# A change to a kernel

A Trainium2 kernel in raw Bass. Each change is traced through the code before it is run; then its result is given, and at the end why.

## The inputs

From the reference program:

~~~python
D_MODEL = 1024
BATCH = 1
SEQ = 512
DEPTH = 1
DEC_BATCH = 8
DEC_SEQ = 4
PAST_LEN = 4096
PAGE_SIZE = 128
MIX_WIDTH = D_MODEL
POOL_WIDTH = MIX_WIDTH // 2
POOL_WINDOWS = (2, 4, 8, 16)
POOL_GROUPS = len(POOL_WINDOWS)
POOL_GROUP_DIM = POOL_WIDTH // POOL_GROUPS
POOL_BUF = max(POOL_WINDOWS) - 1
SGU_WIDTH = MIX_WIDTH - POOL_WIDTH
SGU_HEADS = 4
SGU_HEAD_DIM = SGU_WIDTH // SGU_HEADS
CHUNK = 128
IN_WIDTH = POOL_WIDTH + 2 * SGU_WIDTH
N_EXPERTS = 32
TOP_K = 4
D_FF = D_MODEL
SWIGLU_LIMIT = 7.0
SWIGLU_ALPHA = 1.702
MOE_BLOCK = 128
PLE_DIM = 256
RMS_EPS = 1e-6
LN_EPS = 1e-5
kernel_name = "hybrid_pool_sgu_moe_decoder_step"
_drawn_inputs = setup_inputs
def setup_inputs(seed: int = 0) -> dict:
    key = jax.random.key(seed)
    ks = jax.random.split(key, 32)
    f32 = jnp.float32
    nrm = lambda k, shape, scale: jax.random.normal(k, shape, f32) * scale
    return {
        "x_prompt": nrm(ks[0], (BATCH, SEQ, D_MODEL), 1.0),
        "x_sample": nrm(ks[1], (DEC_BATCH, DEC_SEQ, D_MODEL), 1.0),
        "state_pool": nrm(ks[2], (DEPTH, DEC_BATCH, POOL_BUF, POOL_WIDTH), 1.0),
        "p_prompt": nrm(ks[3], (DEPTH, BATCH, SEQ, PLE_DIM), 1.0),
        "p_sample": nrm(ks[4], (DEPTH, DEC_BATCH, DEC_SEQ, PLE_DIM), 1.0),
        "norm_mix": 1.0 + nrm(ks[5], (DEPTH, D_MODEL), 0.01),
        "w_in": nrm(ks[6], (DEPTH, D_MODEL, IN_WIDTH), D_MODEL ** -0.5),
        "w_pool": nrm(ks[7], (DEPTH, POOL_GROUPS, POOL_GROUP_DIM, POOL_GROUP_DIM), POOL_GROUP_DIM ** -0.5),
        "pool_scale": 1.0 + nrm(ks[8], (DEPTH, POOL_GROUPS, POOL_GROUP_DIM), 0.1),
        "sgu_ln_g": 1.0 + nrm(ks[9], (DEPTH, SGU_HEADS, SGU_HEAD_DIM), 0.01),
        "sgu_ln_b": nrm(ks[10], (DEPTH, SGU_HEADS, SGU_HEAD_DIM), 0.01),
        "sgu_w": nrm(ks[11], (DEPTH, SGU_HEADS, CHUNK, CHUNK), CHUNK ** -0.5),
        "sgu_b": 1.0 + nrm(ks[12], (DEPTH, SGU_HEADS, CHUNK), 0.1),
        "w_out": nrm(ks[13], (DEPTH, MIX_WIDTH, D_MODEL), MIX_WIDTH ** -0.5),
        "norm_ffn": 1.0 + nrm(ks[14], (DEPTH, D_MODEL), 0.01),
        "w_router": nrm(ks[15], (DEPTH, D_MODEL, N_EXPERTS), D_MODEL ** -0.5),
        "b_router": nrm(ks[16], (DEPTH, N_EXPERTS), 0.01),
        "w_up": nrm(ks[17], (DEPTH, N_EXPERTS, D_MODEL, 2 * D_FF), D_MODEL ** -0.5),
        "b_up": nrm(ks[18], (DEPTH, N_EXPERTS, 2 * D_FF), 0.01),
        "w_down": nrm(ks[19], (DEPTH, N_EXPERTS, D_FF, D_MODEL), D_FF ** -0.5),
        "b_down": nrm(ks[20], (DEPTH, N_EXPERTS, D_MODEL), 0.01),
        "w_ple_gate": nrm(ks[21], (DEPTH, D_MODEL, D_MODEL), D_MODEL ** -0.5),
        "w_ple_proj": nrm(ks[22], (DEPTH, PLE_DIM, D_MODEL), PLE_DIM ** -0.5),
        "norm_final": 1.0 + nrm(ks[23], (D_MODEL,), 0.01),
    }
def setup_inputs(seed=0):
    import zlib
    import numpy as np
    out = dict(_drawn_inputs(seed))
    spreads = {}
    factors = {'sgu_ln_g': 19.588,
     'sgu_ln_b': 65.024,
     'b_up': 8.0,
     'b_down': 59.875,
     'norm_final': 194.799,
     'norm_mix': 2.748,
     'norm_ffn': 10.959,
     'b_router': 8.0}
    for name, (base, spread) in spreads.items():
        noise = np.random.default_rng([zlib.crc32(name.encode()), seed]).standard_normal(out[name].shape)
        drawn = base * np.exp(spread * noise) if base else spread * noise
        out[name] = __import__('jax').numpy.asarray(drawn.astype(out[name].dtype))
    for name, factor in factors.items():
        out[name] = (out[name] * factor).astype(out[name].dtype)
    return out
~~~

## The kernel

This version passes the check below. Parts that the changes do not touch are left out, as marked.

~~~python
from contextlib import ExitStack
import concourse.bass as bass
from concourse import mybir
F32 = mybir.dt.float32
F32R = mybir.dt.float32r
I32 = mybir.dt.int32
U32 = mybir.dt.uint32
ALU = mybir.AluOpType
ACT = mybir.ActivationFunctionType
AX = mybir.AxisListType
P = 128
RING = 6
SPLIT = 3
UP_CHUNKS = 8
# ... lines 15 to 18 left out
def build(nc, x_prompt, x_sample, state_pool, p_prompt, p_sample, norm_mix, w_in, w_pool, pool_scale,
# ... lines 20 to 22 left out
    SEQ, D = x_prompt.shape[1:]
    DB, DS = x_sample.shape[:2]
    NS = DB * DS
    T = SEQ + NS
    TT = SEQ // P + 1
    LAST = TT - 1
    NT = [P] * LAST + [NS]
# ... lines 30 to 35 stand in the diff
    SG = (IN - PW) // 2
    E = w_router.shape[2]
    FF = w_down.shape[2]
    TOPK = 4
# ... lines 40 to 43 left out
    LEAD = 16
    SB = LEAD + DS
    EXT = LEAD + SEQ + DB * SB
    NORM_EPS, LN_EPS = 1e-6, 1e-5
    LIMIT, ALPHA = 7.0, 1.702
    xn_dram = nc.dram_tensor("xn_rows", [T, D], F32, kind="Internal").ap()
    y4_dram = nc.dram_tensor("expert_rows", [T * TOPK, D], F32, kind="Internal").ap()
    up_dram = w_up.rearrange("a e (c p) n -> (a e c) p n", p=P)
    dn_dram = w_down.rearrange("a e (c j p) n -> (a e c) p j n", p=P, j=2)
    ctx = ExitStack()
    with ctx:
        def sb(name, shape, dt=F32, scope=ctx):
            return scope.enter_context(nc.sbuf_tensor(name, shape, dt))
        def sem(name):
            return ctx.enter_context(nc.semaphore(name))
        ident = sb("ident", [P, P])
        resid = sb("resid", [P, TT, D])
# ... lines 61 to 73 left out
        over_i = sb("over_i", [P, 1], I32)
# ... lines 75 to 80 stand in the diff
        with ExitStack() as s:
            bias_hl = sb("bias_hl", [P, 2 * FF + D], F32R, scope=s)
# ... lines 83 to 91 left out
        gates = sb("gates", [P, TT, 4, E])
# ... lines 93 to 99 stand in the diff
        with ExitStack() as s:
# ... lines 101 to 113 left out
        with ExitStack() as s:
            w_u_hi = sb("w_u_hi", [P, KD, SG], F32R, scope=s)
            w_z_lo = sb("w_z_lo", [P, KD, PW], F32R, scope=s)
            w_u_lo = sb("w_u_lo", [P, KD, SG], F32R, scope=s)
        with ExitStack() as s:
# ... lines 119 to 141 stand in the diff
                sumB = sb("sumB", [P, EXT], scope=s2)
                diff = sb("diff", [P, T], scope=s2)
                gated = sb("gated", [P, T], scope=s2)
# ... lines 145 to 156 left out
            chosen = sb("chosen", [P, TT, TOPK, E], scope=s)
# ... lines 158 to 163 stand in the diff
            scaleT = sb("scaleT", [P, G], scope=s)
            same_seq = sb("same_seq", [P, DB, DS], scope=s)
            block_w = sb("block_w", [P, G, NS], scope=s)
            rep = sb("rep", [P, NS], scope=s)
# ... lines 168 to 173 stand in the diff
            mean_var = sb("mean_var", [P, TT, G, 2], scope=s)
# ... lines 175 to 179 left out
            sq2 = sb("sq2", [P, TT], scope=s)
            var2 = sb("var2", [P, TT], scope=s)
            rstd2 = sb("rstd2", [P, TT], scope=s)
            w_router_sb = sb("w_router_sb", [P, KD, E], scope=s)
# ... lines 184 to 186 left out
            before = sb("before", [P, P], scope=s)
# ... lines 188 to 206 left out
            w_hi = sb("w_hi", [P, SPLIT, 2 * FF], F32R, scope=s)
            w_lo = sb("w_lo", [P, SPLIT, 2 * FF], F32R, scope=s)
# ... lines 209 to 222 left out
        with ExitStack() as s:
# ... lines 224 to 230 left out
            gate_hi = [sb(f"gate_hi{i}", [P, 2, D], F32R, scope=s) for i in range(2)]
# ... lines 232 to 237 left out
        w_z_hi = (w_z_hi0, w_z_hi1)
# ... lines 239 to 245 stand in the diff
        ps = ctx.enter_context(nc.psum_tensor("ps", [P, 8, 512], F32))
        START = [("xT", 0), ("xT", 1), ("v", 0), ("xT", 2), ("v", 1), ("xT", 3), ("v", 2), ("xT", 4), ("misc", 0), ("v", 3),
                 ("blockw", 0), ("v", 4)]
# ... lines 249 to 256 stand in the diff
            EMPTIED[name] = sum(w == who for _, w in JOBS[:n + 1])
        s_job = sem("job_filled")
        s_emptied = {"A": sem("job_emptied_act"), "V": sem("job_emptied_dve")}
        def bank(name, b=0):
            return ps[:, 2 * (JOB[name] % 4) + b, :]
# ... lines 262 to 264 left out
        h2_banks = ps[:, 4:6, :]
        logits_bank = ps[:, 6, :]
        rank_bank = ps[:, 7, :]
        count_cols = ps[:, 6, 2 * E:3 * E]
# ... lines 269 to 274 stand in the diff
        def job_free(pe, name):
            n = JOB[name]
            if n >= 4:
                old, who = JOBS[n - 4]
                pe.wait_ge(s_emptied[who], EMPTIED[old])
        def job_filled(eng, name):
            eng.wait_ge(s_job, JOB[name] + 1)
        ld = {n: sem("ld_" + n) for n in (
# ... lines 283 to 287 left out
        s_sq = sem("squares_summed")
# ... lines 289 to 301 left out
        s_mix = sem("mix_written")
        s_xrow = [sem(f"xn_rows_stored_{t}") for t in range(TT)]
        s_top = sem("tops")
        s_exp = sem("exps")
        s_mask = sem("masks")
        s_route = sem("routing_ready")
        s_bias_hi = sem("bias_hi")
        s_bias = sem("bias_table")
        s_out = sem("outputs_stored")
        ring = [sem(f"raw_landed_{i}") for i in range(RING)]
        s_hi = sem("chunk_hi")
# ... lines 313 to 318 stand in the diff
        s_h2d = sem("h2T_copied")
        s_lgp = sem("logits_summed")
# ... lines 321 to 372 left out
        s_ghi = sem("gate_weights_hi")
# ... lines 374 to 412 left out
        def _(sp):
# ... lines 414 to 436 left out
            load(sgu_bias[:].rearrange("p h i -> p (h i)"), sgu_b.rearrange("a h i -> (a h i)").partition_broadcast(P), "small")
# ... lines 438 to 444 stand in the diff
            w_out_v = w_out.rearrange("a (i k p) n -> p (a i) k n", p=P, k=KD // 2)
            sp.wait_ge(s_job, JOB[("z", G - 1)] + 1)
            load(w_out_a[:], w_out_v[:, 0], "w_out")
            sp.wait_ge(s_job, JOB[("u", G - 1)] + 1)
            load(w_out_b[:, 0:KD // 4, :], w_out_v[:, 1, 0:KD // 4, :], "w_out2")
# ... lines 450 to 457 stand in the diff
                        wait_lo(sp, J, s - RING)
                    return
                lo = sp.to_reg(J * STEP_CHUNKS + (s - RING + 1))
# ... lines 461 to 471 stand in the diff
                for c in range(UP_CHUNKS):
# ... lines 473 to 494 stand in the diff
            with sp.Fori(0, E - 1) as J:
# ... lines 496 to 505 left out
            for c in range(DN_CHUNKS):
                load_dn(n_over + (E - 1), UP_CHUNKS + c, e_dn, c)
            J = n_over + (E - 1)
# ... lines 509 to 515 stand in the diff
                if i >= YB:
                    sp.wait_ge(s_comb, i - YB + 1)
                for h in range(2):
                    sp.dma_start(YK[i % YB][0:NT[t], 2 * h:2 * h + 2, :].rearrange("p k d -> p (k d)"),
                                 y4[t * P:t * P + NT[t], h * 2 * D:(h + 1) * 2 * D]).then_inc(s_yk[i % YB][h], 16)
                if i == 1:
                    sp.dma_start(gain_f[:], norm_final.partition_broadcast(P)).then_inc(ld["gain_f"], 16)
            for i, t in enumerate(TORD):
                sp.wait_ge(s_orow, i + 1)
                dst = y_prompt[0, t * P:(t + 1) * P, :] if t < LAST else y_sample.rearrange("b s d -> (b s) d")
                if i < LAST:
                    sp.dma_start(dst, out_rows[0:NT[t], i % 2, :]).then_inc(s_ost[i % 2], 16)
                else:
                    sp.dma_start(dst[:, 0:512], out_rows[0:NT[t], i % 2, 0:512]).then_inc(s_ost[i % 2], 16)
                    sp.wait_ge(s_orow_b, 1)
# ... lines 531 to 537 stand in the diff
# ... lines 538 to 606 left out
            pool.wait_ge(s_job, JOB[("u", G - 1)] + 1)
            pool.memset(x_rows[:], 0.0).then_inc(s_xzero, 1)
            pool.wait_ge(s_xzero, 1)
            pool.wait_ge(s_sum, G)
            pool.memset(bias_hl[2 * E:P, 0:2 * FF].bitcast(F32), 0.0).then_inc(s_bias, 1)
            pool.wait_ge(s_bias, 1)
            pool.memset(bias_hl[3 * E:P, 2 * FF:].bitcast(F32), 0.0).then_inc(s_bias, 1)
            pool.wait_ge(s_bias, 2)
            pool.wait_ge(s_sum, G)
            for t in range(TT):
                pool.wait_ge(s_var, TT + t + 1)
                pool.tensor_tensor(rstd2[:, t:t + 1], var2[:, t:t + 1], half_neg[:, 0:1], ALU.pow).then_inc(s_rstd, 1)
            last_token = pool.to_reg(T - 1)
# ... lines 620 to 660 left out
        def _(act):
# ... lines 662 to 703 left out
            for g in range(G):
# ... lines 705 to 710 left out
                act.activation(ext[:, g, LEAD + SEQ:].rearrange("p (b s) -> p b s", b=DB)[:, :, LEAD:],
                               new.rearrange("p (b s) -> p b s", b=DB), ACT.Copy).then_inc(s_emptied["A"], 1)
            job_filled(act, ("newpool", 0))
# ... lines 714 to 740 stand in the diff
                act.activation(bias_hl[0:3 * E, 2 * FF:], bias_raw[0:3 * E, 2 * FF:], ACT.Copy).then_inc(s_bias_hi, 1)
            def exponentials(t):
# ... lines 743 to 757 stand in the diff
            act.activation(pT[:, :, 0:SEQ], ps[:, 0:KP, :], ACT.Copy).then_inc(s_pTd, 1)
            act.wait_ge(s_pTp, 2)
            act.activation(pT[:, :, SEQ:T], ps[:, 3, 0:KP * NS].rearrange("p (k n) -> p k n", n=NS), ACT.Copy).then_inc(s_pTd, 1)
            def hi_part(J, s):
                wait_landed(act, J, s)
# ... lines 763 to 769 stand in the diff
            act.wait_ge(s_outp, TT)
            act.wait_ge(s_lgp, TT)
# ... lines 772 to 818 left out
# ... lines 819 to 825 stand in the diff
# ... lines 826 to 890 left out
        def _(pe):
# ... lines 892 to 950 left out
            def project(name, w_hi_of, w_lo, g):
                job_free(pe, name)
                cols = slice(g * P, (g + 1) * P)
                for k in range(KD):
                    for b in range(2):
                        half = slice(b * HT, (b + 1) * HT)
                        pe.matmul(bank(name, b)[:, 0:HT], w_hi_of(k)[:, cols], xTh[:, k, half], start=(k == 0), stop=False,
                                  skip_group_check=True)
                        pe.matmul(bank(name, b)[:, 0:HT], w_lo[:, k, cols], xTh[:, k, half], start=False, stop=False,
                                  skip_group_check=True)
                for k in range(KD):
                    for b in range(2):
                        half = slice(b * HT, (b + 1) * HT)
                        mm = pe.matmul(bank(name, b)[:, 0:HT], w_hi_of(k)[:, cols], xTl[:, k, half], start=False,
                                       stop=(k == KD - 1), skip_group_check=True)
                mm.then_inc(s_job, 1)
# ... lines 967 to 978 left out
            mm.then_inc(s_job, 1)
# ... lines 980 to 992 stand in the diff
                pe.wait_ge(s_emptied["V"], EMPTIED[("blockw", 0)])
                for t in range(LAST):
# ... lines 995 to 1027 stand in the diff
                    mm = pe.transpose(h2_banks[:, k // 4, (k % 4) * P:(k % 4 + 1) * P], resid[:, t, k * P:(k + 1) * P], ident[:])
# ... lines 1029 to 1041 stand in the diff
                if t > 0:
                    pe.wait_ge(s_rkd, t)
                    pe.wait_ge(s_mask, t)
                for i in range(t):
                    pe.matmul(rank_bank[:, 0:E], ones_r[:], mask[:, i, :], start=(i == 0), stop=False)
                pe.wait_ge(s_mask, t + 1)
                pe.matmul(rank_bank[:, 0:E], before_r[0:n, :], mask[0:n, t, :], start=(t == 0), stop=True).then_inc(s_rkp, 1)
            def slots(t):
# ... lines 1050 to 1052 left out
                for k in range(TOPK):
                    mm = pe.matmul(slot_cols, picks[:, k, t, :], chosen_row[:, t, k, :], start=(t == 0 and k == 0),
# ... lines 1055 to 1071 stand in the diff
                for k in range(KP):
# ... lines 1073 to 1171 left out
            def step(J, first=False, over=False):
# ... lines 1173 to 1183 left out
                for c in range(DN_CHUNKS):
# ... lines 1185 to 1189 left out
                    if c > 0:
                        dn_lo(J, 2 * UP_CHUNKS + c - 1, c - 1)
                    else:
                        up_lo(J, 2 * UP_CHUNKS - 1, UP_CHUNKS - 1)
                        x_transposes(J + 2)
            pe.wait_ge(s_bias, 4)
            pe.wait_ge(s_sld, 1)
            pe.wait_ge(s_ple0d, 1)
            up_bias(0)
            x_transposes(0)
# ... lines 1200 to 1297 left out
        def _(dve):
# ... lines 1299 to 1345 left out
            def difference(g):
# ... lines 1347 to 1355 left out
                dve.scalar_tensor_tensor(out=diff[:, SEQ:T].rearrange("p (b s) -> p b s", b=DB),
                                         in0=new(sumA[:, LEAD + SEQ:]), scalar=w, in1=new(ext[:, g, LEAD + SEQ:]),
                                         op0=ALU.mult, op1=ALU.subtract).then_inc(s_diff, 1)
# ... lines 1359 to 1367 stand in the diff
                for h in range(G):
                    v = v_sb[0:n, t, h * P:(h + 1) * P]
                    ins = dve.tensor_scalar(v, v, mean_var[0:n, t, h, 0:1], ln_rstd[0:n, t, h:h + 1], ALU.subtract, ALU.mult)
                link(ins)
# ... lines 1372 to 1382 stand in the diff
                dve.tensor_tensor(gated[:, SEQ:].rearrange("p (b s) -> p b s", b=DB),
# ... lines 1384 to 1391 stand in the diff
            layernorm_apply(0)
# ... lines 1393 to 1405 left out
            dve.tensor_copy(scaleT[:], bank(name, 1)[:, G * n:G * n + G]).then_inc(s_emptied["V"], 1)
# ... lines 1407 to 1425 left out
            dve.tensor_tensor(w_u_lo[:], w_u_sb[:], w_u_hi[:].bitcast(F32), ALU.subtract).then_inc(s_wul, 1)
            layernorm_stats(4)
            layernorm_apply(4)
            dve.wait_ge(ld["small"], 16)
# ... lines 1430 to 1438 stand in the diff
                dve.scalar_tensor_tensor(out=logits[:, t, :], in0=logits_bank[:, 0:E], scalar=rstd2[:, t:t + 1], in1=b_router_sb[:],
                                         op0=ALU.mult, op1=ALU.add).then_inc(s_lgd, 1)
# ... lines 1441 to 1454 left out
            def ranks(t):
                dve.wait_ge(s_rkp, t + 1)
                dve.tensor_tensor(route_tmp[:, t], chosen[:, t],
                                  rank_bank[:, 0:E].rearrange("p (o e) -> p o e", o=1).to_broadcast([P, TOPK, E]),
                                  ALU.mult).then_inc(s_rkd, 1)
                dve.wait_ge(s_rkd, t + 1)
                link(dve.tensor_reduce(pos[:, t, :], route_tmp[:, t], AX.X, ALU.add))
                dve.tensor_tensor(picks[:, :, t, :], slot_iota[:].rearrange("p (o n) -> p o n", o=1).to_broadcast([P, TOPK, P]),
                                  pos[:, t, :].rearrange("p (k o) -> p k o", o=1).to_broadcast([P, TOPK, P]),
                                  ALU.is_equal).then_inc(s_picks, 1)
            dve.wait_ge(ld["gain2"], 16)
            dve.wait_ge(s_const, 11)
            dve.wait_ge(ld["router"], 32)
            dve.tensor_tensor(w_router_sb[:], w_router_sb[:], gain2T[:].rearrange("p (k o) -> p k o", o=1).to_broadcast([P, KD, E]),
                              ALU.mult).then_inc(s_wr, 1)
# ... lines 1470 to 1475 stand in the diff
                dve.wait_ge(s_outp, i + 1)
# ... lines 1477 to 1480 left out
                if i > 0:
                    ranks(i - 1)
# ... lines 1483 to 1503 stand in the diff
            def per_expert(a):
# ... lines 1505 to 1580 left out
            def activation(u):
                dve.wait_ge(s_gs, u + 1)
                dve.wait_ge(s_lin, u + 1)
                dve.scalar_tensor_tensor(out=lin[:], in0=lin[:], scalar=1.0, in1=glu[:], op0=ALU.add,
                                         op1=ALU.mult).then_inc(s_act, 1)
# ... lines 1586 to 1661 left out
            def b_down_add(j):
# ... lines 1663 to 1665 left out
                dve.tensor_tensor(resid[0:n, t, :], resid[0:n, t, :], pair(BD_BANK[j])[0:n].rearrange("p a n -> p (a n)"),
# ... lines 1667 to 1673 stand in the diff
# ... lines 1674 to 1781 left out
~~~

## The check

Each version is built for the chip and then run in the instruction-level simulator with its race detector on. The run must end, and the outputs must be finite and agree with the reference within bounds. A version can fail by a data race, a semaphore race, a deadlock, NaN or inf, wrong values, a read of memory that it has not written, or a refusal by the build. The simulator fills memory that was never written with NaN and refuses most reads of bytes that still belong to an earlier tile. The race detector takes semaphore waits and drains, with what follows from them, as order. Queue order serves between TensorE's matmuls and transposes, except in the row-tile case below; on another engine it does not order a compute instruction's write after an earlier compute instruction's read, whatever the distance. It also counts as data races, when nothing orders them, two engines on one PSUM bank and 32-partition quadrant, reads included; two matmuls from different row tiles of one tiling mode into one bank and quadrant; and two Pool instructions in which different Q7 cores both read or both write the same 16 partitions, the cores being counted from each operand's start partition. A wait on an engine's compute instruction covers its earlier compute instructions. Most reads of SBUF or PSUM bytes last written under another tensor's name are refused, padding included.

## Change 1, to the kernel above

~~~diff
--- before.py
+++ after.py
@@ -30,6 +30,7 @@
     PW = state_pool.shape[3]
     PB = state_pool.shape[2]
     G = PW // P
+    LASTG = G - 1
     WINDOWS = (2, 4, 8, 16)
     KD = D // P
     IN = w_in.shape[2]
@@ -75,6 +76,8 @@
         cur_expert = sb("cur_expert", [P, 1])
         bias_row = sb("bias_row", [P, 1])
         half_neg = sb("half_neg", [P, 16])
+        with ExitStack() as s:
+            w_out_hi1 = sb("w_out_hi1", [P, D], F32R, scope=s)
         ple0 = sb("ple0", [P, D])
         with ExitStack() as s:
             xTh = sb("xTh", [P, KD, T], F32R, scope=s)
@@ -93,7 +96,9 @@
         with ExitStack() as s:
             xTl = sb("xTl", [P, KD, T], F32R, scope=s)
         with ExitStack() as s:
-            bias_raw = sb("bias_raw", [P, 2 * FF + D], scope=s)
+            w_out_hi23 = sb("w_out_hi23", [P, 2, D], F32R, scope=s)
+            sb("p_pT_gatesT", [P, 2 * D], scope=s)
+            junk2 = sb("junk2", [P, D], scope=s)
         with ExitStack() as s:
             gate = sb("gate", [P, 2, D], scope=s)
         w_proj_sb = sb("w_proj_sb", [P, KP, D])
@@ -119,23 +124,35 @@
             w_out_b = sb("w_out_b", [P, KD // 2, D], scope=s)
             w_out_a = sb("w_out_a", [P, KD // 2, D], scope=s)
         with ExitStack() as s:
+            w_out_lo_b = sb("w_out_lo_b", [P, KD // 2, D], F32R, scope=s)
+            w_out_lo_a = sb("w_out_lo_a", [P, KD // 2, D], F32R, scope=s)
+            w_out_hi_b = sb("w_out_hi_b", [P, KD // 2, D], F32R, scope=s)
+        with ExitStack() as s:
             raw = sb("raw", [P, RING, 2 * FF], scope=s)
+        yk0 = sb("raw_4_5", [P, TOPK, D])
         with ExitStack() as s:
             gate_lo = sb("gate_lo", [P, KD, D], F32R, scope=s)
-        sb("raw_slots", [P, 4, 2 * FF])
-        yk0 = sb("raw_4_5", [P, TOPK, D])
-        with ExitStack() as s:
+        sb("raw_0_to_3", [P, 4, 2 * FF])
+        with ExitStack() as s:
+            with ExitStack() as s2:
+                ext_hi = sb("ext_hi", [P, G, EXT], F32R, scope=s2)
+                uT_hi = sb("uT_hi", [P, G, T], F32R, scope=s2)
             ext = sb("ext", [P, G, EXT], scope=s)
             with ExitStack() as s2:
                 w_z_hi1 = sb("w_z_hi1", [P, KD // 2, PW], F32R, scope=s2)
             uT = sb("uT", [P, G, T], scope=s)
-            gain = sb("gain", [P, D], scope=s)
             gain2 = sb("gain2", [P, D], scope=s)
-            xn = sb("xn", [P, 2, D], scope=s)
             with ExitStack() as s2:
+                gain = sb("gain", [P, D], scope=s2)
+                xn = sb("xn", [P, 2, D], scope=s2)
                 w_z_hi0 = sb("w_z_hi0", [P, KD // 2, PW], F32R, scope=s2)
-            h2T = sb("h2T", [P, 2, KD, P], scope=s)
-            junk = sb("junk", [P, D], scope=s)
+                junk = sb("junk", [P, D], scope=s2)
+            mix_lo = sb("mix_lo", [P, KD - 1, T], F32R, scope=s)
+            xn2 = sb("xn2", [P, D], scope=s)
+            h2T = sb("h2T", [P, KD, P], scope=s)
+            sb("rest_of_junk", [P, 4 * D + KD // 2 * PW - (KD - 1) * T - 2 * D], scope=s)
+            with ExitStack() as s2:
+                bias_raw = sb("bias_raw", [P, 2 * FF + D], scope=s2)
             with ExitStack() as s2:
                 v_sb = sb("v_sb", [P, TT, SG], scope=s2)
                 sumA = sb("sumA", [P, EXT], scope=s2)
@@ -158,6 +175,8 @@
             sb("rest_of_sgu_weights", [P, 4 * G * P - 3 * TT * TOPK * E], scope=s)
             ln_g = sb("ln_g", [P, SG], scope=s)
             ln_b = sb("ln_b", [P, SG], scope=s)
+            with ExitStack() as s2:
+                mix_lo7 = sb("mix_lo7", [P, T], F32R, scope=s2)
             state_sb = sb("state_sb", [P, PW], scope=s)
             scale4 = sb("scale4", [G, P], scope=s)
             gain2_rows = sb("gain2_rows", [KD, P], scope=s)
@@ -168,6 +187,8 @@
             head_fix = sb("head_fix", [P, G, LEAD], scope=s)
             new_cols = sb("new_cols", [P, G, NS], scope=s)
             pos_iota = sb("pos_iota", [P, LEAD], scope=s)
+            with ExitStack() as s2:
+                w_out_hi0 = sb("w_out_hi0", [P, D], F32R, scope=s2)
             pool_rows = sb("pool_rows", [P, PW], scope=s)
             pool_rows_s = sb("pool_rows_s", [P, PW], scope=s)
             stats = sb("stats", [P, G, 6], scope=s)
@@ -239,7 +260,7 @@
         w_z_halves = [slice(i * KD // 2, (i + 1) * KD // 2) for i in range(2)]
         HT = T // 2
         assert SEQ > HT
-        STORES = 3 + DB
+        POOL_STORES = 2 + DB
         YB = 2
         YK = (yk0, yk1)
         ple = [ple0[:], ple1[:]] + [ple_rest[:, t] for t in range(TT - 2)]
@@ -249,8 +270,9 @@
         assert TT == 5
         JOBS = [(name, "A" if name[0] == "v" else "V") for name in START]
         JOBS += [(("z", g), "A") for g in range(G)] + [(("newpool", 0), "A")]
-        for g in range(G):
+        for g in range(LASTG):
             JOBS += [(("u", g), "A"), (("pool", g), "V"), (("gating", g), "V")]
+        JOBS += [(("gating", LASTG), "V"), (("u", LASTG), "A"), (("pool", LASTG), "V")]
         JOB = {name: n for n, (name, _) in enumerate(JOBS)}
         EMPTIED = {}
         for n, (name, who) in enumerate(JOBS):
@@ -269,6 +291,16 @@
         slot_cols = ps[:, 2, 0:E]
         ple_banks = ps[:, 0:2, :]
         gates_banks = ps[:, 4:6, :]
+        def slot(s):
+            return (s + 2) % RING
+        def w_out_part(k):
+            return (1, 2, 3, 3, 4, 4, 5, 5)[k]
+        def w_out_hi(k):
+            return (w_out_hi0[:], w_out_hi1[:], w_out_hi23[:, 0], w_out_hi23[:, 1])[k] if k < KD // 2 else w_out_hi_b[:, k - KD // 2]
+        def w_out_lo(k):
+            return (w_out_lo_a, w_out_lo_b)[k // (KD // 2)][:, k % (KD // 2)]
+        def mix_low(k):
+            return mix_lo[:, k] if k < KD - 1 else mix_lo7[:]
         def out_banks(i):
             n = 2 if i % 2 == 0 else 0
             return ps[:, n:n + 2, :]
@@ -313,6 +345,12 @@
         s_lo = sem("chunk_lo")
         s_hused = sem("chunk_hi_used")
         s_lused = sem("chunk_lo_used")
+        s_mixlo = sem("mix_low_parts")
+        s_gated = sem("gated_products")
+        s_woh = sem("w_out_high_parts")
+        s_wol = sem("w_out_low_parts")
+        s_outa = sem("last_tile_half_summed")
+        s_pout = sem("pools_stored")
         s_outp = sem("out_summed")
         s_outd = sem("out_added")
         s_h2p = sem("h2_transposed")
@@ -438,7 +476,7 @@
             load(gain2[:], norm_ffn[0].partition_broadcast(P), "gain2")
             load(w_router_sb[:], w_router[0].rearrange("(k p) e -> p k e", p=P), "router")
             load(b_router_sb[:], b_router[0].partition_broadcast(P), "router")
-            sp.dma_start(new_pool_sample[0, :, 0:PB - DS, :], state_pool[0, :, DS:PB, :]).then_inc(s_out, 16)
+            sp.dma_start(new_pool_sample[0, :, 0:PB - DS, :], state_pool[0, :, DS:PB, :]).then_inc(s_pout, 16)
             sp.wait_ge(s_job, JOB[("v", LAST)] + 1)
             for k in range(0, KD, 4):
                 load(w_u_sb[:, k:k + 4, :], w_in_v[:, k:k + 4, PW:PW + SG], "w_u")
@@ -450,8 +488,8 @@
             load(w_out_b[:, KD // 4:, :], w_out_v[:, 1, KD // 4:, :], "w_out3")
             def raw_free(J, s):
                 if isinstance(J, int):
-                    if s in (RING - 2, RING - 1):
-                        sp.wait_ge(s_job, JOB[("u", G - 1)] + 1)
+                    if s < 2:
+                        sp.wait_ge(s_outa, 1)
                     else:
                         sp.wait_ge(s_outp, TT)
                     if STEP_CHUNKS * J + s >= RING:
@@ -461,11 +499,11 @@
                 sp.wait_ge(s_lo, lo)
             def load_up(J, s, e, c):
                 raw_free(J, s)
-                sp.dma_start(raw[:, s % RING, :], up_dram[bass.ds(e * UP_CHUNKS + c, 1), :, :].rearrange(
+                sp.dma_start(raw[:, slot(s), :], up_dram[bass.ds(e * UP_CHUNKS + c, 1), :, :].rearrange(
                     "a p n -> p (a n)")).then_inc(ring[s % RING], 16)
             def load_dn(J, s, e, c):
                 raw_free(J, s)
-                sp.dma_start(raw[:, s % RING, :].rearrange("p (j n) -> p j n", j=2),
+                sp.dma_start(raw[:, slot(s), :].rearrange("p (j n) -> p j n", j=2),
                              dn_dram[bass.ds(e * DN_CHUNKS + c, 1), :, :, :].rearrange(
                                  "a p j n -> p (a j) n")).then_inc(ring[s % RING], 16)
             def step(J, e_up, e_dn):
@@ -473,22 +511,20 @@
                     load_up(J, UP_CHUNKS + c, e_up, c)
                 for c in range(DN_CHUNKS):
                     load_dn(J, 2 * UP_CHUNKS + c, e_dn, c)
-            for c in range(RING - 2, RING):
-                load_up(0, c, 0, c)
             sp.wait_ge(s_mix, 2 * G)
-            sp.wait_ge(s_out, 16 * STORES)
+            sp.wait_ge(s_out, 16)
             for t in range(TT):
                 if t == LAST - 1:
-                    sp.wait_ge(s_bias, 4)
                     load(p_sb[:, 0:LAST, :], p_prompt[0, 0].rearrange("(t p) n -> p t n", p=P), "p")
                     load(p_sb[0:NS, LAST, :], p_sample.rearrange("a b s n -> (a b s) n"), "p")
+                if t == LAST:
+                    sp.wait_ge(s_outa, 1)
                     load(w_proj_sb[:], w_ple_proj.rearrange("a (k p) n -> p (a k) n", p=P), "ple")
-                if t == LAST:
-                    load_up(0, 0, 0, 0)
-                    load_up(0, 1, 0, 1)
+                    for c in range(4):
+                        load_up(0, c, 0, c)
                 sp.wait_ge(s_xn, TT + t + 1)
-                sp.dma_start(xn_dram[t * P:t * P + NT[t], :], xn[0:NT[t], t % 2, :]).then_inc(s_xrow[t], 16)
-            for c in (*range(2, RING - 2), *range(RING, UP_CHUNKS)):
+                sp.dma_start(xn_dram[t * P:t * P + NT[t], :], xn2[0:NT[t], :]).then_inc(s_xrow[t], 16)
+            for c in range(4, UP_CHUNKS):
                 if c == FIRST_GATHER:
                     sp.wait_ge(s_gather, 16)
                 load_up(0, c, 0, c)
@@ -509,7 +545,7 @@
             gate_v = w_ple_gate.rearrange("a (c j p) n -> (a c) p j n", p=P, j=2)
             for c in range(DN_CHUNKS):
                 raw_free(J, STEP_CHUNKS + c)
-                sp.dma_start(raw[:, c, :].rearrange("p (j n) -> p j n", j=2), gate_v[c]).then_inc(ring[c], 16)
+                sp.dma_start(raw[:, slot(c), :].rearrange("p (j n) -> p j n", j=2), gate_v[c]).then_inc(ring[c], 16)
             sp.wait_ge(s_scat, 16 * n_over + 16 * E)
             y4 = y4_dram.rearrange("(t k) d -> t (k d)", k=TOPK)
             for i, t in enumerate(TORD):
@@ -531,7 +567,8 @@
                     sp.dma_start(dst[:, 512:], out_rows[0:NT[t], i % 2, 512:]).then_inc(s_ost[i % 2], 16)
             sp.wait_ge(s_ost[0], 16 * ((TT + 1) // 2 + 1))
             sp.wait_ge(s_ost[1], 16 * (TT // 2))
-            sp.wait_ge(s_out, 16 * STORES)
+            sp.wait_ge(s_out, 16)
+            sp.wait_ge(s_pout, 16 * POOL_STORES)
         @block.gpsimd
         def _(pool):
             chain = [0]
@@ -714,27 +751,36 @@
             act.activation(pool_rows[0:PB, :], bank(("newpool", 0))[0:PB, :], ACT.Copy).then_inc(s_achain, 1)
             act.activation(pool_rows_s[0:NS, :], bank(("newpool", 0), 1)[0:NS, :], ACT.Copy).then_inc(s_emptied["A"], 1)
             act.wait_ge(s_achain, 1)
-            act.dma_start(new_pool_prompt[0, 0], pool_rows[0:PB, :]).then_inc(s_out, 16)
+            act.dma_start(new_pool_prompt[0, 0], pool_rows[0:PB, :]).then_inc(s_pout, 16)
             act.wait_ge(s_emptied["A"], EMPTIED[("newpool", 0)])
             for b in range(DB):
-                act.dma_start(new_pool_sample[0, b, PB - DS:PB, :], pool_rows_s[b * DS:(b + 1) * DS, :]).then_inc(s_out, 16)
+                act.dma_start(new_pool_sample[0, b, PB - DS:PB, :], pool_rows_s[b * DS:(b + 1) * DS, :]).then_inc(s_pout, 16)
             for g in range(G):
                 name = ("u", g)
+                if g == LASTG:
+                    act.wait_ge(ld["w_out"], 16)
+                    act.wait_ge(s_pout, 16 * POOL_STORES)
+                    act.activation(w_out_hi0[:], w_out_a[:, 0], ACT.Copy).then_inc(s_woh, 1)
+                    act.activation(w_out_hi1[:], w_out_a[:, 1], ACT.Copy).then_inc(s_woh, 1)
                 job_filled(act, name)
                 act.activation(uT[:, g, :].rearrange("p (b n) -> p b n", b=2), banks(name)[:, :, 0:HT],
                                ACT.Gelu).then_inc(s_emptied["A"], 1)
             act.wait_ge(s_v, TT)
             act.dma_start(new_sgu_v.rearrange("a b s c -> (a b s) c"), v_sb[0:NS, LAST, :]).then_inc(s_out, 16)
+            act.activation(w_out_hi23[:], w_out_a[:, 2:4], ACT.Copy).then_inc(s_woh, 1)
             act.wait_ge(s_mix, 2 * G)
-            act.wait_ge(s_out, 16 * STORES)
+            act.wait_ge(s_out, 16)
             for i in range(2):
                 act.dma_start(bias_raw[i * E:(i + 1) * E, 0:2 * FF], b_up[0]).then_inc(ld["bias"], 16)
             for i in range(3):
                 act.dma_start(bias_raw[i * E:(i + 1) * E, 2 * FF:], b_down[0]).then_inc(ld["bias"], 16)
+            for i in range(2):
+                act.wait_ge(ld[("w_out2", "w_out3")[i]], 16)
+                act.activation(w_out_hi_b[:, 2 * i:2 * i + 2], w_out_b[:, 2 * i:2 * i + 2], ACT.Copy).then_inc(s_woh, 1)
             def square2(t):
                 act.wait_ge(s_outd, t + 1)
                 act.wait_ge(s_sq, TT + t)
-                act.activation(junk[:], resid[:, t, :], ACT.Square, accum_out=sq2[:, t:t + 1]).then_inc(s_sq, 1)
+                act.activation(junk2[:], resid[:, t, :], ACT.Square, accum_out=sq2[:, t:t + 1]).then_inc(s_sq, 1)
             def bias_high():
                 act.wait_ge(ld["bias"], 80)
                 act.activation(bias_hl[0:2 * E, 0:2 * FF], bias_raw[0:2 * E, 0:2 * FF], ACT.Copy)
@@ -743,15 +789,13 @@
                 act.wait_ge(s_top, t + 1)
                 act.activation(exps[:, t, :], top8[:, t, 0:TOPK], ACT.Exp, bias=neg_max[:, t:t + 1],
                                accum_out=exp_sum[:, t:t + 1]).then_inc(s_exp, 1)
+            bias_high()
             for t in range(TT):
                 square2(t)
-                if t == 1:
-                    bias_high()
-                if t >= 2:
-                    act.wait_ge(s_lgp, t - 1)
+                if t >= 1:
+                    act.wait_ge(s_lgp, t)
                 act.wait_ge(s_h2p, t + 1)
-                act.activation(h2T[:, t % 2, :, :], h2_banks.rearrange("p a (b n) -> p (a b) n", n=P),
-                               ACT.Copy).then_inc(s_h2d, 1)
+                act.activation(h2T[:], h2_banks.rearrange("p a (b n) -> p (a b) n", n=P), ACT.Copy).then_inc(s_h2d, 1)
                 if t > 0:
                     exponentials(t - 1)
             act.wait_ge(s_pTp, 1)
@@ -763,7 +807,7 @@
                 wait_split_used(act, s_hused, J, s)
                 if not (isinstance(J, int) and STEP_CHUNKS * J + s < SPLIT):
                     wait_lo(act, J, s - SPLIT)
-                act.activation(w_hi[:, s % SPLIT, :], raw[:, s % RING, :], ACT.Copy).then_inc(s_hi, 1)
+                act.activation(w_hi[:, s % SPLIT, :], raw[:, slot(s), :], ACT.Copy).then_inc(s_hi, 1)
             exponentials(LAST)
             for t in range(TT):
                 act.wait_ge(s_xrow[t], 16)
@@ -819,7 +863,7 @@
             J = n_over + (E - 1)
             def gate_high(c):
                 wait_landed(act, J, STEP_CHUNKS + c)
-                act.activation(gate_hi[c][:].rearrange("p j n -> p (j n)"), raw[:, c, :], ACT.Copy).then_inc(s_ghi, 1)
+                act.activation(gate_hi[c][:].rearrange("p j n -> p (j n)"), raw[:, slot(c), :], ACT.Copy).then_inc(s_ghi, 1)
             hi_part(J, UP_CHUNKS)
             hi_part(J, UP_CHUNKS + 1)
             act.wait_ge(s_lused, J * STEP_CHUNKS + UP_CHUNKS)
@@ -980,13 +1024,13 @@
             pe.wait_ge(s_wuh, 1)
             pe.wait_ge(s_wul, 1)
             pe.wait_ge(ld["pool_w"], 16)
-            for g in range(G):
-                project(("u", g), lambda k: w_u_hi[:, k], w_u_lo, g)
+            def pool_products(g):
                 name = ("pool", g)
                 job_free(pe, name)
                 pe.wait_ge(s_diff, g + 1)
                 pe.matmul(bank(name), w_pool_sb[:, g, :], diff[:, 0:SEQ], start=True, stop=True)
                 pe.matmul(bank(name, 1)[:, 0:NS], w_pool_sb[:, g, :], diff[:, SEQ:T], start=True, stop=True).then_inc(s_job, 1)
+            def gating_products(g):
                 name = ("gating", g)
                 job_free(pe, name)
                 pe.wait_ge(s_v, TT)
@@ -995,33 +1039,55 @@
                     pe.matmul(bank(name)[:, t * P:(t + 1) * P], v_sb[:, t, g * P:(g + 1) * P], wsT[:, g, :], start=True, stop=True)
                 pe.matmul(bank(name, 1)[:, 0:NS], v_sb[0:NS, LAST, g * P:(g + 1) * P], block_w[0:NS, g, :],
                           start=True, stop=True).then_inc(s_job, 1)
-            pe.wait_ge(ld["w_out"], 16)
+            for g in range(G):
+                project(("u", g), lambda k: w_u_hi[:, k], w_u_lo, g)
+                pool_products(g)
+                if g < LASTG:
+                    gating_products(g)
+                if g == LASTG - 1:
+                    gating_products(LASTG)
             pe.wait_ge(ld["router"], 32)
             pe.wait_ge(s_const, 11)
-            def out_part(i, half, b):
+            def out_part(i, ks, part):
                 n = NT[i]
-                if half == 0 and b == 0:
-                    if i < 2:
-                        pe.wait_ge(s_emptied["V"], EMPTIED[("gating", G - 2 + i)])
+                first = part == 0 and ks[0] == 0
+                last = part == 2 and ks[-1] == KD - 1
+                if first:
+                    if i == 0:
+                        pe.wait_ge(s_emptied["V"], EMPTIED[("gating", G - 2)])
+                    elif i == 1:
+                        pe.wait_ge(s_emptied["V"], EMPTIED[("pool", LASTG)])
                     else:
                         pe.wait_ge(s_outd, i - 1)
-                for k in range(w_z_halves[half].start, w_z_halves[half].stop):
-                    if i == 0 and b == 0:
-                        pe.wait_ge(s_mix, 2 * G - 1 if k < KD - 1 else 2 * G)
-                        if k == KD // 2:
-                            pe.wait_ge(ld["w_out2"], 16)
-                        if k == 3 * KD // 4:
-                            pe.wait_ge(ld["w_out3"], 16)
-                    rows_k = ext[:, k, LEAD + i * P:LEAD + i * P + n] if k < G else uT[:, k - G, i * P:i * P + n]
-                    w = (w_out_a, w_out_b)[half][:, k % (KD // 2), b * 512:(b + 1) * 512]
-                    mm = pe.matmul(out_banks(i)[0:n, b, :], rows_k, w, start=(k == 0), stop=(k == KD - 1),
-                                   skip_group_check=True)
-                if half == 1 and b == 1:
+                if i == 0:
+                    if part == 0:
+                        pe.wait_ge(s_woh, w_out_part(ks[-1]))
+                        pe.wait_ge(s_mix, (2 * (G - 1) if ks[-1] < LASTG else 2 * G - 1) if ks[-1] < G else 2 * G)
+                    elif part == 1:
+                        if ks[-1] < G:
+                            pe.wait_ge(s_emptied["V"], EMPTIED[("pool", ks[-1])])
+                        else:
+                            pe.wait_ge(s_mixlo, G)
+                    else:
+                        pe.wait_ge(s_wol, w_out_part(ks[-1]))
+                for b in range(2):
+                    for k in ks:
+                        cols = slice(i * P, i * P + n)
+                        if part == 1:
+                            rows_k = mix_low(k)[:, cols]
+                        else:
+                            rows_k = ext_hi[:, k, LEAD + i * P:LEAD + i * P + n] if k < G else uT_hi[:, k - G, cols]
+                        w = w_out_lo(k) if part == 2 else w_out_hi(k)
+                        mm = pe.matmul(out_banks(i)[0:n, b, :], rows_k, w[:, b * 512:(b + 1) * 512], start=(first and k == 0),
+                                       stop=(last and k == KD - 1), skip_group_check=True)
+                if last:
                     mm.then_inc(s_outp, 1)
+                elif i == LAST and part == 2:
+                    mm.then_inc(s_outa, 1)
             def h2_transposes(t):
                 pe.wait_ge(s_outd, t + 1)
                 if t == 0:
-                    pe.wait_ge(s_emptied["A"], EMPTIED[("u", G - 1)])
+                    pe.wait_ge(s_emptied["V"], EMPTIED[("gating", LASTG)])
                 else:
                     pe.wait_ge(s_h2d, t)
                 for k in range(KD):
@@ -1029,13 +1095,13 @@
                 mm.then_inc(s_h2p, 1)
             def router(t):
                 if t == 0:
-                    pe.wait_ge(s_emptied["V"], EMPTIED[("pool", G - 1)])
+                    pe.wait_ge(s_emptied["A"], EMPTIED[("u", LASTG)])
                 else:
                     pe.wait_ge(s_lgd, t)
                 pe.wait_ge(s_h2d, t + 1)
                 pe.wait_ge(s_wr, 1)
                 for k in range(KD):
-                    mm = pe.matmul(logits_bank[:, 0:E], h2T[:, t % 2, k, :], w_router_sb[:, k, :], start=(k == 0), stop=(k == KD - 1))
+                    mm = pe.matmul(logits_bank[:, 0:E], h2T[:, k, :], w_router_sb[:, k, :], start=(k == 0), stop=(k == KD - 1))
                 mm.then_inc(s_lgp, 1)
             def ranks(t):
                 n = NT[t]
@@ -1055,17 +1121,30 @@
                                    stop=(t == LAST and k == TOPK - 1))
                 if t == LAST:
                     mm.then_inc(s_slp, 1)
-            for i in range(TT):
-                out_part(i, 0, 0)
-                out_part(i, 0, 1)
-                if i > 0:
-                    h2_transposes(i - 1)
-                out_part(i, 1, 0)
-                if i > 0:
-                    router(i - 1)
-                out_part(i, 1, 1)
-                if i > 0:
-                    ranks(i - 1)
+            halves = (range(0, KD // 2), range(KD // 2, KD))
+            for ks in (range(0, 2), range(2, KD // 2)):
+                for part in range(3):
+                    for i in range(2):
+                        out_part(i, ks, part)
+            for part in range(3):
+                out_part(0, halves[1], part)
+            out_part(1, halves[1], 0)
+            h2_transposes(0)
+            out_part(1, halves[1], 1)
+            router(0)
+            out_part(1, halves[1], 2)
+            for i in range(2, TT):
+                out_part(i, halves[0], 0)
+                if i == 2:
+                    ranks(0)
+                out_part(i, halves[0], 1)
+                h2_transposes(i - 1)
+                out_part(i, halves[0], 2)
+                out_part(i, halves[1], 0)
+                router(i - 1)
+                out_part(i, halves[1], 1)
+                out_part(i, halves[1], 2)
+                ranks(i - 1)
             pe.wait_ge(ld["p"], 32)
             pe.wait_ge(s_outd, LAST)
             for t in range(LAST):
@@ -1359,9 +1438,15 @@
             def pool_out(g):
                 name = ("pool", g)
                 job_filled(dve, name)
-                dve.tensor_scalar(ext[:, g, LEAD:LEAD + SEQ], bank(name), scaleT[:, g:g + 1], None, ALU.mult).then_inc(s_mix, 1)
-                dve.tensor_scalar(ext[:, g, LEAD + SEQ:LEAD + T], bank(name, 1)[:, 0:NS], scaleT[:, g:g + 1], None,
-                                  ALU.mult).then_inc(s_emptied["V"], 1)
+                dve.tensor_scalar(ext_hi[:, g, LEAD:LEAD + SEQ], bank(name), scaleT[:, g:g + 1], None, ALU.mult)
+                dve.tensor_scalar(ext_hi[:, g, LEAD + SEQ:LEAD + T], bank(name, 1)[:, 0:NS], scaleT[:, g:g + 1], None,
+                                  ALU.mult).then_inc(s_mix, 1)
+                dve.wait_ge(s_mix, 2 * g + 1)
+                dve.scalar_tensor_tensor(out=mix_lo[:, g, 0:SEQ], in0=bank(name), scalar=scaleT[:, g:g + 1],
+                                         in1=ext_hi[:, g, LEAD:LEAD + SEQ].bitcast(F32), op0=ALU.mult, op1=ALU.subtract)
+                dve.scalar_tensor_tensor(out=mix_lo[:, g, SEQ:T], in0=bank(name, 1)[:, 0:NS], scalar=scaleT[:, g:g + 1],
+                                         in1=ext_hi[:, g, LEAD + SEQ:LEAD + T].bitcast(F32), op0=ALU.mult,
+                                         op1=ALU.subtract).then_inc(s_emptied["V"], 1)
             def layernorm_apply(t):
                 n = NT[t]
                 dve.wait_ge(s_lnr, t + 1)
@@ -1372,11 +1457,11 @@
                 v = v_sb[0:n, t, :]
                 link(dve.tensor_tensor(v, v, ln_g[0:n, :], ALU.mult))
                 dve.tensor_tensor(v, v, ln_b[0:n, :], ALU.add).then_inc(s_v, 1)
-            def gating_out(g):
+            def gating_sum(g):
                 name = ("gating", g)
                 job_filled(dve, name)
                 if g >= 1:
-                    dve.wait_ge(s_mix, 2 * g)
+                    dve.wait_ge(s_mixlo, g)
                 dve.tensor_tensor(gated[:, 0:SEQ].rearrange("p (t n) -> p t n", n=P),
                                   bank(name).rearrange("p (t n) -> p t n", n=P),
                                   sgu_bias[:, g:g + 1, :].to_broadcast([P, LAST, P]), ALU.add)
@@ -1384,8 +1469,20 @@
                                   bank(name, 1)[:, 0:NS].rearrange("p (b s) -> p b s", b=DB),
                                   sgu_bias[:, g:g + 1, 0:DS].to_broadcast([P, DB, DS]), ALU.add).then_inc(s_emptied["V"], 1)
                 dve.wait_ge(s_emptied["V"], EMPTIED[name])
+            def gating_out(g):
                 dve.wait_ge(s_emptied["A"], EMPTIED[("u", g)])
-                dve.tensor_tensor(uT[:, g, :], gated[:], uT[:, g, :], ALU.mult).then_inc(s_mix, 1)
+                dve.tensor_tensor(gated[:], gated[:], uT[:, g, :], ALU.mult).then_inc(s_gated, 1)
+                dve.wait_ge(s_gated, g + 1)
+                dve.tensor_copy(uT_hi[:, g, :], gated[:]).then_inc(s_mix, 1)
+                dve.wait_ge(s_mix, 2 * g + 2)
+                dve.tensor_tensor(mix_low(G + g), gated[:], uT_hi[:, g, :].bitcast(F32), ALU.subtract).then_inc(s_mixlo, 1)
+            def w_out_low(part):
+                ks = {1: slice(0, 1), 2: slice(1, 2), 3: slice(2, 4), 4: slice(0, 2), 5: slice(2, 4)}[part]
+                raw_w, low = ((w_out_a, w_out_lo_a) if part < 4 else (w_out_b, w_out_lo_b))
+                high = {1: w_out_hi0[:].rearrange("p (k n) -> p k n", k=1), 2: w_out_hi1[:].rearrange("p (k n) -> p k n", k=1),
+                        3: w_out_hi23[:], 4: w_out_hi_b[:, 0:2], 5: w_out_hi_b[:, 2:4]}[part]
+                dve.wait_ge(s_woh, part)
+                dve.tensor_tensor(low[:, ks], raw_w[:, ks], high.bitcast(F32), ALU.subtract).then_inc(s_wol, 1)
             dve.wait_ge(ld["ln"], 32)
             x_low(3)
             layernorm_stats(0)
@@ -1430,9 +1527,16 @@
             difference(0)
             for g in range(G):
                 pool_out(g)
-                if g < G - 1:
+                if g < LASTG:
                     difference(g + 1)
-                gating_out(g)
+                    gating_sum(g)
+                    gating_out(g)
+                if g == LASTG - 1:
+                    gating_sum(LASTG)
+                    w_out_low(1)
+                    w_out_low(2)
+            gating_out(LASTG)
+            w_out_low(3)
             def logits_top(t):
                 dve.wait_ge(s_lgp, t + 1)
                 dve.wait_ge(s_rstd, TT + t + 1)
@@ -1470,6 +1574,13 @@
             dve.tensor_copy(ones_r[:], ones[:])
             dve.tensor_copy(before_r[:], before[:])
             dve.tensor_tensor(mask0[:, 0, :], ones[:, 0:E], ones[:, 0:E], ALU.subtract)
+            w_out_low(4)
+            w_out_low(5)
+            dve.wait_ge(s_bias_hi, 1)
+            dve.tensor_tensor(bias_hl[E:2 * E, 0:2 * FF], bias_raw[E:2 * E, 0:2 * FF],
+                              bias_hl[E:2 * E, 0:2 * FF].bitcast(F32), ALU.subtract).then_inc(s_bias, 1)
+            dve.tensor_tensor(bias_hl[2 * E:3 * E, 2 * FF:], bias_raw[2 * E:3 * E, 2 * FF:],
+                              bias_hl[2 * E:3 * E, 2 * FF:].bitcast(F32), ALU.subtract).then_inc(s_bias, 1)
             for i in range(TT):
                 if i > 0:
                     logits_top(i - 1)
@@ -1483,21 +1594,15 @@
                 dve.wait_ge(s_sq, TT + i + 1)
                 dve.tensor_scalar(var2[:, i:i + 1], sq2[:, i:i + 1], 1.0 / D, NORM_EPS, ALU.mult, ALU.add).then_inc(s_var, 1)
                 dve.wait_ge(s_rstd, TT + i + 1)
-                if i >= 2:
-                    dve.wait_ge(s_xrow[i - 2], 16)
-                dve.scalar_tensor_tensor(out=xn[:, i % 2, :], in0=resid[:, i, :], scalar=rstd2[:, i:i + 1], in1=gain2[:],
+                if i >= 1:
+                    dve.wait_ge(s_xrow[i - 1], 16)
+                dve.scalar_tensor_tensor(out=xn2[:], in0=resid[:, i, :], scalar=rstd2[:, i:i + 1], in1=gain2[:],
                                          op0=ALU.mult, op1=ALU.mult).then_inc(s_xn, 1)
-                if i == 2:
-                    dve.wait_ge(s_bias_hi, 1)
-                    dve.tensor_tensor(bias_hl[E:2 * E, 0:2 * FF], bias_raw[E:2 * E, 0:2 * FF],
-                                      bias_hl[E:2 * E, 0:2 * FF].bitcast(F32), ALU.subtract).then_inc(s_bias, 1)
-                    dve.tensor_tensor(bias_hl[2 * E:3 * E, 2 * FF:], bias_raw[2 * E:3 * E, 2 * FF:],
-                                      bias_hl[2 * E:3 * E, 2 * FF:].bitcast(F32), ALU.subtract).then_inc(s_bias, 1)
             logits_top(LAST)
             def lo_part(J, s):
                 wait_split_used(dve, s_lused, J, s)
                 wait_hi(dve, J, s)
-                dve.tensor_tensor(w_lo[:, s % SPLIT, :], raw[:, s % RING, :], w_hi[:, s % SPLIT, :].bitcast(F32),
+                dve.tensor_tensor(w_lo[:, s % SPLIT, :], raw[:, slot(s), :], w_hi[:, s % SPLIT, :].bitcast(F32),
                                   ALU.subtract).then_inc(s_lo, 1)
             def by_choice(a):
                 return a.rearrange("p t (k o) -> p t k o", o=1)
@@ -1667,7 +1772,7 @@
                                   ALU.add).then_inc(s_bd, 1)
             def gate_low(c):
                 dve.wait_ge(s_ghi, c + 1)
-                dve.tensor_tensor(gate_lo[:, 2 * c:2 * c + 2, :].rearrange("p j n -> p (j n)"), raw[:, c, :],
+                dve.tensor_tensor(gate_lo[:, 2 * c:2 * c + 2, :].rearrange("p j n -> p (j n)"), raw[:, slot(c), :],
                                   gate_hi[c][:].rearrange("p j n -> p (j n)").bitcast(F32), ALU.subtract).then_inc(s_glo, 1)
             for x in range(DN_CHUNKS):
                 lo_part(J, UP_CHUNKS + x)
~~~

### Trace

1. The hunks, in order.
- `LASTG = 3` is added. `w_out_hi1` takes the bytes of `ple0`.
- `w_out_hi23`, a 2D filler and `junk2` take the place of `bias_raw` (bytes of `xTl`, later `w_proj_sb`).
- `w_out_lo_b/lo_a/hi_b` lie over the raw region. `raw_4_5` moves to its front.
- `ext_hi/uT_hi` lie over `ext/uT`. `mix_lo`, `xn2` and `h2T` lie over `gain/xn/w_z_hi0/junk`. `bias_raw` lies over `v_sb/sumA`. `mix_lo7` lies over `state_sb`, `w_out_hi0` over `pool_rows*`.
- `STORES` becomes `POOL_STORES`. The last gating job moves before the last u. Helpers and six semaphores are added.
- SP: `s_pout`, `slot(s)`, new waits and load order.
- ACT: high parts of `w_out`, `junk2`, an early `bias_high()`, one `h2T`.
- PE: job order, and `out_part` with three products.
- DVE: high and low parts, `w_out_low`, earlier `s_bias` increments, one `xn2`, `slot(s)`.

2. Layout, in fp32 elements. The first scope is gain 1024 + xn 2048 + w_z_hi0 2048 + junk 1024 = 6144. Its successor is mix_lo 7*544 = 3808, xn2 1024, h2T 1024, rest 4096+2048-3808-2048 = 288, total 6144. `w_out_hi0` is 1024 = 512+512. Raw is 6*2048 = 12288 = 4096+8192. The replacements match, and no total grows here.

3. Does `ext_hi` sit exactly on `ext`, and `uT_hi` on `uT`? Each pair has equal shapes and order: G*EXT = 4*688, then G*T = 4*544. `pool_out(g)` writes row g only, and `difference(g+1)` reads row g+1 of `ext`. `gating_out(g)` reads `uT[:, g]`, waits `s_gated` g+1, then writes `uT_hi[:, g]`. PE reads columns LEAD to LEAD+T-1 = 559, all written as `ext_hi`. No foreign-name read.

4. Job order. Jobs are START 0-11, z 12-15, newpool 16, u0 17, pool0 18, gating0 19, and so on: u2 23, pool2 24, gating2 25, gating3 26, u3 27, pool3 28. PE runs u2, pool2, gating2, gating3, then u3, pool3: the same order. DVE empties pool2, gating2 and gating3 (`gating_sum(LASTG)` at g=2), then pool3: the same order. Bank pairs are gating2 2-3, gating3 4-5, u3 6-7, pool3 0-1. `out_part(0)` uses 2-3 after gating2, `out_part(1)` uses 0-1 after pool3, h2 uses 4-5 after gating3, and logits and ranks use 6 and 7 after u3. The four first-use waits name exactly those jobs.

5. `s_mix` is 2g+1 after `pool_out(g)` and 2g+2 after `gating_out(g)`. For g=3 `pool_out` reaches 7 and the wait is 7. PE waits 6 for k 0-1, 7 for k 2-3 and 8 for k 4-7. `gating_sum(g)` waits `s_mixlo` g before it overwrites `gated`; g=3 has 3 from `gating_out(2)`. No cycle: gating_sum(3) does not need u3.

6. `w_out` parts. `s_woh` runs 1 to 5: hi0, hi1, hi23, then two halves of hi_b. `w_out_low(part)` waits `s_woh` at part, so ACT's read precedes the in-place write of `w_out_lo_a` over `w_out_a`. PE waits `s_wol` 2, 3 and 5. `w_out_hi0` needs the pool stores gone: `act.wait_ge(s_pout, 16 * POOL_STORES)`, 1+1+8 = 10 stores. `w_out_hi_b` lies on `w_u_lo`, free once `s_mix` 8 implies u3. `w_out_hi23` lies on `xTl` and is written after `job_filled` of u3. These close.

7. Raw loads. s=0,1 go to physical slots 2,3 = `w_out_lo_a`, last read by `out_part(4, halves[0], 2)`, which increments `s_outa`. s=2,3 go to slots 4,5 = `w_out_hi_b`, and wait `s_outp` 5. SP waits this before storing xn row 4. Does `s_outp` 5 need that store? PE needs `s_outd` 4 and `s_h2d` 4, while DVE at i=3 needs `s_xrow[2]`, already issued. No deadlock. `gate_lo` chunk c starts at 4096+2048c, the slot 2+c that it reads.

8. `bias_raw` over `v_sb`: ACT waits `s_mix` 8 and `s_out` 16 (only the sgu_v store remains on it) before its DMAs. Five loads give `ld["bias"]` 80. Other tensors at that base are in lines left out. `junk2`'s neighbours too are left out.

9. Accumulation. `start=(first and k == 0)` comes once per bank, in k 0 of part 0. All 24 products per bank then add, and `stop` falls on k=7 of part 2. Tiles 0 and 1 interleave, but in banks 2-3 and 0-1. The Trainium skill's PSUM page makes a second group's `first_mm` harmful only in the same bank and quadrant. Values hold: hi·hi + lo·hi + hi·lo.

10. `s_bias` has two writers. Pool:
`pool.memset(bias_hl[2 * E:P, ...]).then_inc(s_bias, 1)`, `pool.wait_ge(s_bias, 1)`, second memset `.then_inc(s_bias, 1)`, `pool.wait_ge(s_bias, 2)`.
DVE adds two more after `dve.wait_ge(s_bias_hi, 1)`. Were they ordered before the change? They stood at `i == 2`, after `dve.wait_ge(s_rstd, TT + i + 1)` = TT+3. Pool issues those powers only after `pool.wait_ge(s_bias, 2)`. So both Pool increments and both Pool waits came first.

11. Does anything order them now? The DVE lines stand before `for i in range(TT)`, with no `s_rstd` wait of the second norm in front. DVE's waits on the way are `ld["gain2"]`, `s_const` 11, `ld["router"]`, `s_woh` 4 and 5, and `s_bias_hi` 1. ACT reaches `s_bias_hi` through `s_mix` 8, `s_out` 16, `ld["bias"]` 80 and the w_out loads, and `bias_high()` itself waits only `ld["bias"]`. PE's part of the chain ends at pool3 and gating3. Pool's memsets come after `s_job` of u3, the `x_rows` memset and `s_sum`; no printed wait of DVE, ACT, SP or PE in this stretch looks at `s_xzero` or at Pool's `s_bias` increments. `s_const` is a constants count.

12. Consequence: with Pool late, DVE's two increments bring `s_bias` to 2, and Pool's waits for 1 and 2 can be met by them rather than by its own memsets. Even when the `x_rows` memset is quick in practice, the order rests on timing alone. That is a wait which different increments can meet. PE's `pe.wait_ge(s_bias, 4)` is a total and stays sound. The `bias_hl` rows are disjoint (Pool 64-127 and 96-127, DVE 32-63 and 64-95 in the other columns), so no data race between Pool and DVE on `bias_hl` follows.

13. Remaining places. `xn2` single: DVE at i waits `s_xrow[i-1]`. `h2T` single: ACT waits `s_lgp` t before overwriting. `w_proj_sb` over `w_out_hi23` loads after `s_outa`, which covers parts 0 and 1 of k 2-3 of the last tile. `p_sb` no longer waits `s_bias` 4, and `bias_raw` no longer lies there.

14. Weighing: layout, job order, banks and products close. The one fault in printed lines is `s_bias`: the removed placement carried the `s_rstd` ordering that kept DVE's increments after Pool's waits, and nothing printed replaces it. A detector working from order should report a semaphore race there. The aliases in left-out lines stay a smaller risk of another kind.

Verdict before the run: it fails with a semaphore race (chance of passing: 8 in 100).

### Result

The version failed with a semaphore race.

~~~text
SemaphoreRace: DVE (I-4360) increments semaphore 155:bias_table from 2 to 3 and is not ordered after Pool (I-635)'s wait for it >= 1, which can be met by Pool (I-633) (incremented it to 1) and also by this update: on hardware the wait may pass after either.
~~~

## Trying a fix

Steps 10 to 12 found this fault: semaphore 155 is `s_bias`, I-633 and I-635 are Pool's first memset and its wait for 1, and I-4360 is DVE's first increment, 2 to 3. A repair must order DVE's increments behind both Pool increments; a DVE wait for 2 does.

~~~diff
--- before.py
+++ after.py
@@ -1578,4 +1578,5 @@
             w_out_low(5)
             dve.wait_ge(s_bias_hi, 1)
+            dve.wait_ge(s_bias, 2)
             dve.tensor_tensor(bias_hl[E:2 * E, 0:2 * FF], bias_raw[E:2 * E, 0:2 * FF],
                               bias_hl[E:2 * E, 0:2 * FF].bitcast(F32), ALU.subtract).then_inc(s_bias, 1)
~~~

Only Pool's two memsets can bring `s_bias` to 2 before DVE passes, so DVE's increments follow the ones that both Pool waits counted. The total of 4 for PE is unchanged. Pool's memsets need u3, `x_rows` and `s_sum`, nothing that DVE does later, so a deadlock is unlikely. The larger risk is a second fault in the aliases of left-out lines, such as `junk2` or `x_rows`, hidden by the first message. Chance of passing: 77 in 100.

The patched version failed with a data race.

~~~text
RaceCondition: Single-core race (core 0)
WRITE(pT) without proper synchronization with prior op WRITE(junk2) which is Activation instruction #77, but this WRITE is only synchronized with Activation instructions through #75.
Prior Instruction I-918 : ACT Activation wait:S[squares_summed]>=9 out=[dt.float32@junk2_set:[[1024, 128], [1, 1024]], dt.float32@sq2_set+4:[[5, 128], [1, 1]]] in=[dt.float32@resid_set+4096:[[5120, 128], [1, 1024]], 0, 1, 0] func=ActivationFunctionType.Square  update:S[squares_summed]++1
Current Instruction I-925 : ACT Activation wait:S[p_transposed]>=1 out=[dt.float32@pT_set:[[1088, 128], [544, 2], [1, 512]]] in=[dt.float32@ps_set:[[4096, 128], [1, 1024]], 0, 1, 0] func=ActivationFunctionType.Copy  update:S[pT_copied]++1
~~~

### A second try, on top of the first

The run shows the semaphore race gone; a second fault that it hid now shows. I-918 waits `squares_summed` >= 9 and reads `resid` from column 4096, so it is `square2(4)`: its write of `junk2` is ACT instruction #77. I-925 writes `pT[:, :, 0:SEQ]`; it waits only `s_pTp` 1 and is ordered behind ACT through #75. The line that set it off is `junk2`, placed after 2 * D and 2 * D elements, at 4096 to 5119. `pT` has 1088 columns and starts behind `w_proj_sb`, likely behind `p_sb` too, at 2048 + 1280 = 3328, so it ends at 4416, inside `junk2`. ACT must see its own square complete: the square raises `s_sq` from 9 to 10. A wait for 2 * TT before the first `pT` write covers both `pT` writes and keeps the layout.

~~~diff
--- before.py
+++ after.py
@@ -800,4 +800,5 @@
                     exponentials(t - 1)
             act.wait_ge(s_pTp, 1)
+            act.wait_ge(s_sq, 2 * TT)
             act.activation(pT[:, :, 0:SEQ], ps[:, 0:KP, :], ACT.Copy).then_inc(s_pTd, 1)
             act.wait_ge(s_pTp, 2)
~~~

`s_sq` ends at 10, five squares per norm, and DVE already waits for 10 at i = 4, so the count is reachable. ACT issues the last square before this wait, so no cycle arises. A `gatesT` behind `pT` would also meet `junk2`, but later writes on ACT follow the new wait and DVE has seen 10. Aliases in left-out lines, in the raw region and near `x_rows`, remain the main risk. Chance of passing: 77 in 100.

The patched version passed the check.

The pass confirms both waits together; the `s_sq` wait was not tested alone, and the patched version was not run on a chip. The patch cures both faults. `dve.wait_ge(s_bias, 2)` also holds DVE's two `bias_hl` subtractions, and the lines of tile 0 before its `s_rstd` wait, behind Pool's memsets; from that wait on the tile loop stands behind them anyway. The first try's "must" is too strict: a separate semaphore for the memsets, waited on by Pool and by PE, would also remove the race, and would not hold those lines. The place of `pT` behind `p_sb` is a guess at left-out lines, marked likely; the overlap itself is the message's.

## Why change 1 failed

An increment that a wait for a count did not count is safe when it is ordered after that wait, or after the increments that the wait counted. Before the change the `s_rstd` wait at `i == 2` gave DVE that order, since Pool issues those powers only after both of its waits.

The second fault follows the check's rule that queue order serves only between TensorE instructions: two ACT writes to the same bytes need an order that comes from a wait or a drain. Before the change the squares wrote `junk`, which stood in another scope, away from the bytes of `pT`.

By the bytes alone nothing speaks against the early pass: Pool's two memsets touch disjoint bytes, its powers do not read `bias_hl`, and PE's old wait for 4 needed all four increments; but the memsets start at partitions 64 and 96, so different Q7 cores write the same 16 partitions, and Pool's wait for 1 is what keeps the two apart. Not run.

The trace in hindsight. The forecast was right, by the real cause of the first failure. Steps 10 and 11 decided it: the first found the ordering that the old place carried through `s_rstd`, the second found nothing replacing it. The recount agrees: job numbers 25 to 28 with their bank pairs, 10 pool stores, 24 products per bank, 80 for `ld["bias"]`, and disjoint `bias_hl` rows. Step 8 left the neighbours of `junk2` open, and step 14 weighed such aliases as a smaller risk. The second run showed that this risk was real: `pT` shares bytes with `junk2`, so the claim of step 14 that the layout closes was false. With both waits in place, the patched version passed, so the check found no further fault in the aliases of the left-out lines.

To carry over. When a change moves an increment earlier on a semaphore that another engine also increments and waits on, list the waits the old place stood behind and check whether one of them ordered the increment after the other engine's smaller waits, or after the increments that those waits count. When it also moves a scratch tile, check every other reader and writer of the new bytes, before and after, those on the same engine included.
